# A change to a kernel

A Trainium2 kernel in Tile. Each change is traced through the code before it is run; then its result is given, and at the end why.

## The inputs

From the reference program:

~~~python
D_MODEL = 1024
BATCH = 1
SEQ = 512
DEPTH = 1
HEAD_DIM = 64
N_Q_HEADS = 8
N_KV_HEADS = 2
GQA_GROUP = N_Q_HEADS // N_KV_HEADS
D_ATTN = N_Q_HEADS * HEAD_DIM
D_KV = N_KV_HEADS * HEAD_DIM
N_CONV_GROUPS = 8
D_CONV = D_MODEL - D_ATTN
D_MIX = D_ATTN + D_CONV
D_IN = D_ATTN + 2 * D_KV + 3 * D_CONV
WINDOW = 128
BLOCK = 128
CONV_WIDTH = 3
D_FF = 2816
ROPE_THETA = 10000.0
EPS = 1e-6
N_MOD = 6
DEPTH_2 = 2
N_MIXERS = 2
CHUNK = 64
RMS_EPS = 1e-6
RWKV_HEAD = 64
RWKV_HEADS = D_MODEL // RWKV_HEAD
DECAY_LORA = max(32, int(round(1.8 * D_MODEL ** 0.5 / 32)) * 32)
A_LORA = max(32, int(round(1.8 * D_MODEL ** 0.5 / 32)) * 32)
GATE_LORA = max(32, int(round(0.6 * D_MODEL ** 0.8 / 32)) * 32)
GN_EPS = 64e-5
N_SHIFT_MIX = 6
SGU_BLOCK = 128
D_SGU = D_MODEL
SGU_GROUPS = 8
SGU_GROUP_DIM = D_SGU // SGU_GROUPS
LN_EPS = 1e-5
D_FF_2 = -(-8 * D_MODEL // (3 * 256)) * 256
N_A = (DEPTH_2 + 1) // N_MIXERS + (0 if N_MIXERS == 2 else 0)
N_B = DEPTH_2 // N_MIXERS
def setup_inputs(seed=0):
    out = dict(first_inputs(seed))
    for name, value in second_inputs(seed + 1).items():
        if name != "x":
            out[name + "_2"] = value
    return out
def setup_inputs(seed=0):
    import zlib
    import numpy as np
    out = dict(_drawn_inputs(seed))
    spreads = {}
    factors = {'attn_sinks': 3.502, 'ffn_conv_b': 6.948, 'sgu_b_in_2': 4.075, 'sgu_ln_b_2': 7.987}
    for name, (base, spread) in spreads.items():
        noise = np.random.default_rng([zlib.crc32(name.encode()), seed]).standard_normal(out[name].shape)
        drawn = base * np.exp(spread * noise) if base else spread * noise
        out[name] = __import__('jax').numpy.asarray(drawn.astype(out[name].dtype))
    for name, factor in factors.items():
        out[name] = (out[name] * factor).astype(out[name].dtype)
    return out
~~~

## The kernel

This version passes the check below. Parts that the changes do not touch are left out, as marked.

~~~python
import math
from contextlib import ExitStack
import numpy as np
import concourse.bass as bass
import concourse.tile as tile
from concourse import mybir
F32 = mybir.dt.float32
F32R = mybir.dt.float32r
I32 = mybir.dt.int32
AF = mybir.ActivationFunctionType
ALU = mybir.AluOpType
AX = mybir.AxisListType
P = 128
T = 512
NB = 4
D = 1024
KD = 8
FF = 2816
RE = math.exp(-0.5)
TWO_PI = 2.0 * math.pi
def _round_bits(v, bits):
    m, e = math.frexp(v)
    return math.ldexp(round(m * (1 << bits)) / (1 << bits), e)
CW1 = _round_bits(TWO_PI, 8)
# ... lines 25 to 39 stand in the diff
    c[:, C_ID : C_ID + P] = np.eye(P, dtype=np.float32)
    s, t = i[:, None], i[None, :]
    c[:, C_MRW : C_MRW + P] = s < t
    c[:, C_MRW + P : C_MRW + 2 * P] = s <= t
    c[:, C_MRW + 2 * P : C_MRW + 3 * P] = s <= t
    c[:, C_MAT : C_MAT + P] = np.where(t > s, 0.0, -1e30)
    c[:, C_MAT + P : C_MAT + 2 * P] = np.where(t <= s, 0.0, -1e30)
# ... lines 47 to 60 stand in the diff
     ("sgu_b_in_2", 16)],
]
COL = {}
for _t, _l in enumerate(ROWS):
    _o = 0
    for _n, _k in _l:
        COL[_n] = _t * P + _o
        _o += _k
def build(ctx, tc, I, out):
    nc = tc.nc
    V, S, G, TE = nc.vector, nc.scalar, nc.gpsimd, nc.tensor
    cst = ctx.enter_context(tc.tile_pool(name="cst", bufs=1))
    padp = ctx.enter_context(tc.tile_pool(name="padp", bufs=12))
    sml = ctx.enter_context(tc.tile_pool(name="sml", bufs=6))
    pmm = ctx.enter_context(tc.tile_pool(name="pmm", bufs=4, space=bass.MemoryType.PSUM))
# ... lines 76 to 86 stand in the diff
    def T2(name, dt=F32, shape=None):
        return reg["big"].tile(shape or [P, T], dt, tag="t", name=name)
    def PM(name, shape=None):
        return pmm.tile(shape or [P, T], F32, tag="mm", name=name)
    def PS(name, shape=None):
        return psm.tile(shape or [P, T], F32, tag="sm", name=name)
    def PQ(name, shape=None):
        return pqm.tile(shape or [P, T], F32, tag="pq", name=name)
# ... lines 95 to 118 stand in the diff
        return colsf[:, o : o + 1]
    def split(src, name):
        hi = T2(name + "h", F32R)
        lo = T2(name + "l", F32R)
        S.copy(hi, src)
        V.tensor_tensor(out=lo, in0=src, in1=hi, op=ALU.subtract)
        return hi, lo
    def wchunk(W, k0, nk, c0, ncol, name, rows=P):
        raw = reg["wp"].tile([P, nk, ncol], F32, tag="raw", name=name + "r", bufs=reg["raw"])
        w = max(ncol, P)
        hi = reg["wp"].tile([P, nk, w], F32R, tag="hi", name=name + "h")
        lo = reg["wp"].tile([P, nk, w], F32R, tag="lo", name=name + "l")
        if rows == P:
            src = W[k0 * P : (k0 + nk) * P, c0 : c0 + ncol].rearrange("(k p) c -> p k c", p=P)
            nc.sync.dma_start(out=raw, in_=src)
        else:
            nc.sync.dma_start(out=raw[:rows, 0, :], in_=W[k0 : k0 + rows, c0 : c0 + ncol])
        if w > ncol:
            G.memset(hi[:, :, ncol:].bitcast(F32), 0.0)
            G.memset(lo[:, :, ncol:].bitcast(F32), 0.0)
        S.copy(hi[:rows, :, :ncol], raw[:rows])
        V.tensor_tensor(out=lo[:rows, :, :ncol], in0=raw[:rows], in1=hi[:rows, :, :ncol], op=ALU.subtract)
        return hi, lo
    def dense(hs, W, c0, name, ncol=256, k0=0, swap=False):
        nk = len(hs)
        nm = max(1, ncol // P)
        if swap:
            pss = [PM(f"{name}p{m}", [P, 2, 256]) for m in range(2)]
        else:
            pss = [PM(f"{name}p{m}") for m in range(nm)]
        if swap:
            ws = [wchunk(W, k0 + kc, 4, c0, ncol, f"{name}w{kc}") for kc in range(0, nk, 4)]
            for b in range(NB):
                o = pss[b // 2][:, b % 2, :]
                bs = slice(b * P, (b + 1) * P)
                for k in range(nk):
                    hh, hl = hs[k]
                    wh, wl = ws[k // 4]
                    TE.matmul(o, hh[:, bs], wl[:, k % 4, :], start=k == 0, stop=False)
                    TE.matmul(o, hl[:, bs], wh[:, k % 4, :], start=False, stop=False)
                    TE.matmul(o, hh[:, bs], wh[:, k % 4, :], start=False, stop=k == nk - 1)
            return pss
        for kc in range(0, nk, 4):
            n = min(4, nk - kc)
            wh, wl = wchunk(W, k0 + kc, n, c0, ncol, f"{name}w{kc}")
            for m in range(nm):
                ms = slice(m * P, (m + 1) * P)
                for k in range(n):
                    hh, hl = hs[kc + k]
                    first, last = kc + k == 0, kc + k == nk - 1
                    TE.matmul(pss[m], wl[:, k, ms], hh, start=first, stop=False)
# ... lines 170 to 175 stand in the diff
        else:
            sq = T2("sq")
            S.activation(out=sq, in_=src, func=AF.Square)
            G.tensor_tensor(out=acc, in0=acc, in1=sq, op=ALU.add)
    def colsum(acc, name):
        ps = PS(name, [P, NB])
# ... lines 182 to 210 stand in the diff
                if kk == 0 and k == 0:
                    V.tensor_scalar(out=acc, in0=raw[:, k, :], scalar1=ck, scalar2=None, op0=ALU.mult)
                else:
                    V.scalar_tensor_tensor(out=acc, in0=raw[:, k, :], scalar=ck, in1=acc, op0=ALU.mult, op1=ALU.add)
        for q in range(4):
            TE.matmul(ps[:, q : q + 1], acc[:, q * P : (q + 1) * P], ones[:, 0:1], start=True, stop=True)
        V.tensor_tensor(out=modT[:, g * 4 : (g + 1) * 4], in0=ps, in1=colsf[:, COL["ada_b"] + 4 * g : COL["ada_b"] + 4 * g + 4], op=ALU.add)
    SH1, SC1, G1, SH2, SC2, G2 = range(6)
    def mod(i, k):
# ... lines 220 to 289 stand in the diff
        S.activation(out=xq, in_=ps, func=AF.Identity, bias=bias)
        rt = T2(name + "rt")
        for a in range(2):
            nc.scalar.dma_start(out=rt[64 * a : 64 * a + 32], in_=xq[64 * a + 32 : 64 * a + 64])
            nc.scalar.dma_start(out=rt[64 * a + 32 : 64 * a + 64], in_=xq[64 * a : 64 * a + 32])
        V.tensor_tensor(out=xq, in0=xq, in1=ctab, op=ALU.mult)
        G.tensor_tensor(out=rt, in0=rt, in1=stab, op=ALU.mult)
        V.tensor_tensor(out=xq, in0=xq, in1=rt, op=ALU.add)
        if scale:
# ... lines 299 to 309 stand in the diff
    S.activation(out=vT, in_=pss[1], func=AF.Identity, bias=col("b_in", 5))
    kd = []
    for g in range(2):
        t_ = T2(f"kd{g}")
        for a in range(2):
            nc.scalar.dma_start(out=t_[64 * a : 64 * a + 64], in_=kr[64 * g : 64 * g + 64])
        kd.append(t_)
    ps = PS("vtp", [P, NB, P])
    for b in range(NB):
        TE.transpose(ps[:, b, :], vT[:, b * P : (b + 1) * P], ident)
    vtok = T2("vtok", shape=[P, NB, P])
    S.copy(vtok, ps)
    sinkb = cst.tile([P, 8], F32, name="sinkb")
    nc.scalar.dma_start(out=sinkb, in_=I["attn_sinks"].to_broadcast([P, 8]))
    amask = con[:, C_MAT : C_MAT + 256]
    ssa = cst.tile([P, NB], F32, name="ssa")
    yat = []
    def attn_scores(n):
        nk = 256 if n else 128
# ... lines 329 to 331 left out
        for g in range(2):
            for a in range(2):
                sl = slice(64 * a, 64 * a + 64)
# ... lines 335 to 342 left out
        V.tensor_tensor(out=mx, in0=mx, in1=sinkb, op=ALU.max)
        nm = small(f"nm{n}", 8)
        V.tensor_scalar(out=nm, in0=mx, scalar1=-1.0, scalar2=None, op0=ALU.mult)
        es = small(f"es{n}", 8)
        V.tensor_tensor(out=es, in0=sinkb, in1=nm, op=ALU.add)
        S.activation(out=es, in_=es, func=AF.Exp)
# ... lines 349 to 351 left out
        V.tensor_tensor(out=den, in0=den, in1=es, op=ALU.add)
# ... lines 353 to 357 left out
        for hp in range(4):
# ... lines 359 to 369 left out
        V.tensor_tensor(out=y, in0=yp, in1=den.unsqueeze(2).to_broadcast([P, 8, 64]), op=ALU.mult)
        jk = T2("jk", shape=[P, 8, 64])
        S.activation(out=jk, in_=y, func=AF.Square, accum_out=ssa[:, n : n + 1])
        yat.append(y)
    def pad_tile(name, npad):
        t_ = padp.tile([P, 516], F32, tag="pad", name=name)
        if npad:
            G.memset(t_[:, 0:npad], 0.0)
        return t_
    cacc = T2("cacc")
    ycv = []
    st = None
    for cg in range(2):
        pss = dense(hs, w_in, 768 + cg * 256, f"gb{cg}")
        if cg == 0:
            st = attn_scores(0)
        else:
            attn_pv(*st)
            st = attn_scores(2)
        gbt = []
        for m in range(2):
# ... lines 391 to 397 stand in the diff
            st = attn_scores(1)
        else:
            attn_pv(*st)
            st = attn_scores(3)
        cv = []
        for m in range(2):
            j = 2 * cg + m
            pt = pad_tile(f"cp{j}", 2)
            V.scalar_tensor_tensor(out=pt[:, 2 : 2 + T], in0=pss[m], scalar=col("b_in", 14 + j), in1=gbt[m], op0=ALU.add, op1=ALU.mult)
            t_ = T2(f"cv{j}")
            V.tensor_scalar(out=t_, in0=pt[:, 2 : 2 + T], scalar1=col("conv_w", 8 + j), scalar2=None, op0=ALU.mult)
# ... lines 409 to 426 stand in the diff
    for b in range(NB):
        V.tensor_scalar(out=yat[b], in0=yat[b], scalar1=ra[:, b : b + 1], scalar2=None, op0=ALU.mult)
    for k in range(4):
        ps = PS(f"yatp{k}")
        for b in range(NB):
            TE.transpose(ps[:, b * P : (b + 1) * P], yat[b].rearrange("p a c -> p (a c)")[:, k * P : (k + 1) * P], ident)
# ... lines 433 to 466 stand in the diff
        t_ = T2(f"gt{f}")
        V.tensor_scalar(out=t_, in0=gp[:, 2 : 2 + T], scalar1=col("ffn_conv_w", 44 + f), scalar2=col("ffn_conv_b", f), op0=ALU.mult, op1=ALU.add)
        V.scalar_tensor_tensor(out=t_, in0=gp[:, 1 : 1 + T], scalar=col("ffn_conv_w", 22 + f), in1=t_, op0=ALU.mult, op1=ALU.add)
        V.scalar_tensor_tensor(out=t_, in0=gp[:, 0:T], scalar=col("ffn_conv_w", f), in1=t_, op0=ALU.mult, op1=ALU.add)
        S.activation(out=t_, in_=t_, func=AF.Silu)
        return t_
    def act_silu(ps, f):
# ... lines 474 to 507 stand in the diff
    ydr = nc.dram_tensor("yspill", (KD, P, T), F32).ap()
    gdr = nc.dram_tensor("gspill", (2, P, T), F32).ap()
    BS = 32
    NBK = P // BS
    NP_ = 16 * NBK
    dgt = nc.dram_tensor("dg", (4, NBK, 16, BS, BS), F32).ap()
    dtt = nc.dram_tensor("dt", (4, 2, NBK, 16, BS, BS), F32).ap()
    wr = I["rwkv_w_rkv_2"]
    nka = cst.tile([P, 8], F32, name="nka")
    V.tensor_scalar(out=nka, in0=colsf[:, COL["rwkv_k_a_2"] : COL["rwkv_k_a_2"] + 8], scalar1=-1.0, scalar2=1.0, op0=ALU.mult, op1=ALU.add)
    rks = cst.tile([P, 8, 2], F32, name="rks")
    for a in range(2):
        V.tensor_scalar(out=rks[:, :, a], in0=colsf[:, COL["rwkv_r_k_2"] : COL["rwkv_r_k_2"] + 8], scalar1=con[:, C_SEL + a : C_SEL + a + 1], scalar2=None, op0=ALU.mult)
    mnegs = cst.tile([P, 64], F32, name="mnegs")
    bons = cst.tile([P, 64], F32, name="bons")
    facs = cst.tile([P, 32], F32, name="facs")
# ... lines 524 to 526 left out
    rwa = rwx.enter_context(tc.tile_pool(name="rwa", bufs=1))
    inx = ExitStack()
    mxp = inx.enter_context(tc.tile_pool(name="mxp", bufs=1))
    reg["wp"] = inx.enter_context(tc.tile_pool(name="wpb", bufs=2))
    reg["raw"] = 3
    def R2(pool, tag, name, bufs=1, dt=F32, shape=None):
        return pool.tile(shape or [P, T], dt, tag=tag, name=name, bufs=bufs)
    def split_to(src, hi, lo, eng):
        S.copy(hi, src)
        eng.tensor_tensor(out=lo, in0=src, in1=hi, op=ALU.subtract)
# ... lines 537 to 539 left out
        t_ = R2(mxp, "xx", f"xx{k}", 8)
        G.tensor_tensor(out=t_, in0=hp_[k][:, 0:T], in1=hp_[k][:, 1 : 1 + T], op=ALU.subtract)
# ... lines 542 to 549 left out
    def kr_group(m_, w, g, dst, name):
        pss = dense(m_, w, g * 256, f"{name}{g}")
# ... lines 552 to 558 left out
    def prep(j, pool, sfx):
# ... lines 560 to 580 left out
        S.activation(out=sg[:, :, 1:], in_=v4(pw), func=AF.Sigmoid, bias=col("rwkv_w0_2", j))
        at = R2(rwa, "at", f"at{j}")
        pa = lora(1, ma, f"pa{j}")
        S.activation(out=at, in_=pa, func=AF.Sigmoid, bias=col("rwkv_a0_2", j))
        kk = R2(rwa, "kk", f"kk{j}")
        V.tensor_scalar(out=kk, in0=kj, scalar1=col("rwkv_k_k_2", j), scalar2=None, op0=ALU.mult)
        sq = R2(rwa, "sq", f"sq{j}")
        S.activation(out=sq, in_=kk, func=AF.Square)
# ... lines 589 to 592 left out
        V.tensor_tensor(out=dd, in0=sg, in1=sg[:, :, 64:65].to_broadcast([P, NB, 129]), op=ALU.subtract)
        e1 = pad5(f"e1{j}")
        e2 = pad5(f"e2{j}")
        S.activation(out=e1, in_=dd, func=AF.Exp, scale=-RE)
        S.activation(out=e2, in_=dd, func=AF.Exp, scale=RE)
        k2 = R2(rwa, "k2", f"k2{j}")
        V.tensor_scalar(out=k2, in0=at, scalar1=col("rwkv_k_a_2", j), scalar2=nka[:, j : j + 1], op0=ALU.mult, op1=ALU.add)
        V.tensor_tensor(out=k2, in0=k2, in1=kj, op=ALU.mult)
        V.tensor_tensor(out=at, in0=kk, in1=at, op=ALU.mult)
        rk = R2(rwa, "rk", f"rk{j}")
        V.tensor_tensor(out=rk, in0=rj, in1=k2, op=ALU.mult)
        ps = PQ(f"psn{j}", [P, 2, NB, 2])
# ... lines 605 to 609 left out
        V.tensor_scalar(out=mneg, in0=ps[:, 0].rearrange("p a b -> p (a b)"), scalar1=1e-24, scalar2=-1.0, op0=ALU.max, op1=ALU.mult)
# ... lines 611 to 615 left out
        be = R2(pool, "be" + sfx, f"be{j}", 4 if not sfx else 2, shape=[P, NB, P])
        kh = R2(pool, "kh" + sfx, f"kh{j}", 4 if not sfx else 2, shape=[P, NB, P])
        for hf in range(2):
            hs_ = slice(2 * hf, 2 * hf + 2)
            V.tensor_tensor(out=arl[hf][:, :, 0, :], in0=v4(kk)[:, hs_, :], in1=e1[:, hs_, 0:P], op=ALU.mult)
        V.tensor_tensor(out=be, in0=v4(at), in1=e2[:, :, 1:], op=ALU.mult)
        st.update(ar=arl, be=be, kh=kh, fac=facs[:, 4 * j : 4 * j + 4], mneg=mneg, bon=bon)
        pst[j] = st
        n2 = []
        for a in range(2):
            sl = slice(64 * a, 64 * a + 64)
# ... lines 627 to 633 left out
            for n in range(NBK):
                bs = slice(BS * n, BS * n + BS)
# ... lines 636 to 639 left out
        for hf in range(2):
            hs_ = slice(2 * hf, 2 * hf + 2)
            V.tensor_tensor(out=arl[hf][:, :, 1, :], in0=v4(rj)[:, hs_, :], in1=e1[:, hs_, 1:], op=ALU.mult)
        V.tensor_tensor(out=kh, in0=v4(k2), in1=e2[:, :, 1:], op=ALU.mult)
        V.tensor_tensor(out=st["fac"][:, 0:3], in0=e1[:, 0:3, P], in1=e2[:, 1:4, 0], op=ALU.mult)
# ... lines 645 to 664 left out
    def scatter(b):
        for q in range(4):
            for n in range(NBK):
                bs = slice(BS * n, BS * n + BS)
                for w in range(2):
                    nc.sync.dma_start(out=T32[q][w][bs, :, bs], in_=dtt[b][w, n, 4 * q : 4 * q + 4].rearrange("u s t -> s u t"))
    def lev(b):
        lm = con[:, C_LEV : C_LEV + P].bitcast(I32).unsqueeze(1).to_broadcast([P, NB, P])
        lo, hi = slice(0, 64), slice(64, 128)
        scatter(b)
        yield
        for q in range(4):
            st = pst[2 * b + q // 2]
            n2t = st["n2"][q % 2]
# ... lines 679 to 708 left out
    def chain(j):
# ... lines 710 to 718 left out
        def score_a(ch):
            AK = []
            for a in range(2):
                sl = slice(64 * a, 64 * a + 64)
# ... lines 723 to 737 left out
        for ch in range(NB):
# ... lines 739 to 741 left out
            nm = f"u{j}{ch}"
# ... lines 743 to 751 left out
            pu = PM(f"{nm}u", [P, P])
# ... lines 753 to 761 left out
            if ch < NB - 1:
# ... lines 763 to 766 left out
                for a in range(2):
                    sl = slice(64 * a, 64 * a + 64)
# ... lines 769 to 792 left out
        V.tensor_scalar(out=va, in0=mv[:, :, 1], scalar1=64e-5, scalar2=None, op0=ALU.add)
        rs = small(f"rs{j}", 8)
        G.tensor_tensor(out=rs, in0=va, in1=mhalf, op=ALU.pow)
        yield
        V.tensor_tensor(out=yv, in0=yv, in1=mv[:, :, 0:1].to_broadcast([P, 8, 64]), op=ALU.subtract)
        V.tensor_tensor(out=yv, in0=yv, in1=rs.unsqueeze(2).to_broadcast([P, 8, 64]), op=ALU.mult)
        G.tensor_tensor(out=Y, in0=Y, in1=gw.unsqueeze(1).to_broadcast([P, NB, P]), op=ALU.mult)
# ... lines 800 to 804 left out
        V.tensor_tensor(out=yv, in0=yv, in1=bv, op=ALU.add)
# ... lines 806 to 809 left out
        S.activation(out=yt_, in_=pt, func=AF.Identity, bias=col("rwkv_gn_b_2", j))
# ... lines 811 to 824 left out
    def mid(c, w, ncol, c0, name, m_):
        return dense(m_, w, c0, name, ncol=ncol)[0]
    m_ = mixed(3, "xw", G)
    pw = dense(m_, I["rwkv_w1_2"], 0, "lw", ncol=64)[0]
    t_ = R2(mxp, "ev", "tw", 2)
    S.activation(out=t_, in_=pw, func=AF.Tanh)
# ... lines 831 to 833 left out
    t_ = R2(mxp, "ev", "ta", 2)
# ... lines 835 to 839 left out
    def dense_rest():
# ... lines 841 to 845 left out
        for i_, (c0, nc_) in enumerate(((0, 128), (128, 32))):
# ... lines 847 to 852 left out
        for g in range(4):
            pss = dense(mv_, wr[2], g * 256, f"rv{g}", swap=True)
# ... lines 855 to 875 left out
    for q in range(2):
        V.tensor_copy(Xt[q], ident.unsqueeze(1).to_broadcast([P, NB, P]))
    St = [rwp.tile([P, P], F32, name=f"St{q}", bufs=1) for q in range(4)]
    for q in range(4):
        V.memset(St[q], 0.0)
    def ahead(b):
        p, sx = (rwp, "B") if b == 2 else (rwa, "")
        if b < 4:
            yield from prep(2 * b, p, sx)
            yield from prep(2 * b + 1, p, sx)
            yield from inv_blocks(b)
    run(lev(0), inv_blocks(1))
    for b in range(4):
        gs = [chain(2 * b), chain(2 * b + 1), ahead(b + 2)]
        if b + 1 < 4:
            gs.append(lev(b + 1))
        run(*gs)
    rwpx.close()
    rwx.close()
    open_region("c", NBIG)
    mg = []
    for i_ in range(2):
        t_ = T2(f"tg{i_}")
        nc.sync.dma_start(out=t_, in_=gdr[i_])
        mg.append(split(t_, f"mg{i_}"))
    ysp = []
    for j in range(KD):
        g2h, g2l = wchunk(I["rwkv_g2_2"], 0, 1, j * P, P, f"g2_{j}")
        g3h, g3l = wchunk(I["rwkv_g2_2"], 128, 1, j * P, P, f"g3_{j}", rows=32)
        pg = PM(f"pg{j}")
        for i_, (rows, wh, wl, mm) in enumerate(((128, g2h, g2l, mg[0]), (32, g3h, g3l, mg[1]))):
            TE.matmul(pg, wl[:rows, 0, :], mm[0][:rows], start=i_ == 0, stop=False)
            TE.matmul(pg, wh[:rows, 0, :], mm[1][:rows], start=False, stop=False)
            TE.matmul(pg, wh[:rows, 0, :], mm[0][:rows], start=False, stop=i_ == 1)
        yl = T2(f"yl{j}")
        nc.sync.dma_start(out=yl, in_=ydr[j])
        V.tensor_tensor(out=yl, in0=pg, in1=yl, op=ALU.mult)
        ysp.append(split(yl, f"yg{j}"))
    xT = []
    for k in range(KD):
        t_ = T2(f"xb{k}")
        nc.scalar.dma_start(out=t_, in_=xdr[k])
        xT.append(t_)
    def residual(hh, acc, i, nj, name):
        R = bcast(rstd(acc, D, 1e-6, name), name + "R")
        acc2 = T2(name + "a2")
# ... lines 922 to 926 left out
    def normed(acc, i, nj, name):
        R = bcast(rstd(acc, D, 1e-6, name), name + "R")
        o = []
        for k in range(KD):
            t_ = T2(f"{name}t{k}")
            V.scalar_tensor_tensor(out=t_, in0=xT[k], scalar=ng(i, nj, k), in1=R, op0=ALU.mult, op1=ALU.mult)
            o.append(split(t_, f"{name}s{k}"))
        return o
    def proj_out(ysp, W, name):
        hh = []
        acc = T2(name + "acc")
        for g in range(4):
            pss = dense(ysp, W, g * 256, f"{name}{g}")
            for m in range(2):
                k = 2 * g + m
                t_ = T2(f"{name}h{k}")
                S.copy(t_, pss[m])
                mmacc(acc, t_, k == 0)
                hh.append(t_)
        return hh, acc
    def ffn_block(acc, i, name):
# ... lines 948 to 960 stand in the diff
    acc = residual(hh, acc, 0, 1, "rr1")
    acc = ffn_block(acc, 0, "fa")
    hs = normed(acc, 1, 0, "sn")
    w_s = I["sgu_w_in_2"]
    wst_ = [T2(f"wst{q}", shape=[P, 4, P]) for q in range(2)]
    wsn = [T2(f"wsn{q}", shape=[P, 4, P]) for q in range(2)]
    for q in range(2):
        nc.scalar.dma_start(out=wsn[q], in_=I["sgu_ws_2"][q * 4 : (q + 1) * 4].rearrange("g i j -> i g j"))
        ps = PS(f"wsp{q}", [P, 4, P])
        for g in range(4):
            TE.transpose(ps[:, g, :], wsn[q][:, g, :], ident)
        S.copy(wst_[q], ps)
        G.memset(wst_[q][64:128, :, 0:64], 0.0)
# ... lines 974 to 983 left out
    for g in range(4):
        pss = dense(hs, w_s, 1024 + g * 256, f"sv{g}", swap=True)
# ... lines 986 to 995 left out
        V.bn_aggr(out=mv, in_=st6)
        V.tensor_scalar(out=mv[:, 1:2], in0=mv[:, 1:2], scalar1=1e-5, scalar2=None, op0=ALU.add)
        rs = small(f"lrs{b}", 1)
        G.tensor_tensor(out=rs, in0=mv[:, 1:2], in1=mhalf[:, 0:1], op=ALU.pow)
# ... lines 1000 to 1004 left out
    for g in range(4):
        pss = dense(hs, w_s, g * 256, f"su{g}")
# ... lines 1007 to 1010 left out
    ysp = []
    for g in range(8):
        ps = PS(f"sps{g}", [P, NB, P])
        for b in range(NB):
            TE.matmul(ps[:, b, :], vv[b][g // 4][:, (g % 4) * P : (g % 4 + 1) * P], wst_[g // 4][:, g % 4, :], start=True, stop=True)
        t_ = T2(f"sgt{g}", shape=[P, NB, P])
        V.tensor_tensor(out=t_, in0=ps, in1=bsb[g // 4][:, (g % 4) * P : (g % 4 + 1) * P].unsqueeze(1).to_broadcast([P, NB, P]), op=ALU.add)
        tf = t_.rearrange("p a b -> p (a b)")
        V.tensor_tensor(out=tf, in0=tf, in1=ut[g], op=ALU.mult)
        ysp.append(split(tf, f"sgs{g}"))
    hh, acc = proj_out(ysp, I["sgu_w_out_2"], "so")
    acc = residual(hh, acc, 1, 1, "sr1")
    acc = ffn_block(acc, 1, "fb")
# ... lines 1024 to 1040 left out
_KEEP = {"c", "positions", "attn_sinks", "rwkv_gn_w_2"}
def host_arrays(inputs):
    arrays = {}
    for name in _INS:
        a = np.ascontiguousarray(inputs[name])
        if a.dtype.kind in "iu":
            a = a.astype(np.int32)
        if a.ndim > 1 and a.shape[0] == 1 and name not in _KEEP:
            a = a[0]
        arrays[name] = np.ascontiguousarray(a)
    arrays["consts"] = make_consts()
    return arrays
def kernel(**inputs):
    import concourse.bacc as _bacc
    from concourse.bass_utils import run_bass_kernel_spmd as _run
    arrays = host_arrays(inputs)
# ... lines 1057 to 1063 stand in the diff
    return r.results[0]["out_0"].reshape(1, T, D)
~~~

## The check

Each version is built for the chip and then run in the instruction-level simulator with its race detector on. The run must end, and the outputs must be finite and agree with the reference within bounds. A version can fail by a data race, a semaphore race, a deadlock, NaN or inf, wrong values, a read of memory that it has not written, or a refusal by the build. The simulator fills memory that was never written with NaN and refuses most reads of bytes that still belong to an earlier tile. Tile gives a tile its slot at its first write; tiles of one tag take their slots in the order in which the code first writes them, while other ready work may be reordered; a deadlock over slots is found when the kernel is built.

## Change 1, to the kernel above

~~~diff
--- before.py
+++ after.py
@@ -25,15 +25,15 @@
 CW2 = _round_bits(TWO_PI - CW1, 9)
 CW3 = _round_bits(TWO_PI - CW1 - CW2, 9)
 CW4 = float(np.float32(TWO_PI - CW1 - CW2 - CW3))
-NBIG = 64
+NBIG = 47
 MAGIC = 1.5 * 2.0**23
 C_ID = 0
-C_MRW = 128
-C_MAT = 512
-C_INV = 768
-C_LEV = 776
-C_SEL = C_LEV + 128
-C_END = C_SEL + 8
+C_INV = 128
+C_SEL = 136
+C_MRW = 144
+C_MAT = C_MRW + 384
+C_LEV = C_MAT + 256
+C_END = C_LEV + 128
 def make_consts():
     c = np.zeros((P, C_END), np.float32)
     i = np.arange(P)
@@ -47,14 +47,17 @@
     half = 32
     inv = np.float32(10000.0) ** (-np.arange(0, half, dtype=np.float32) / np.float32(half))
     c[:, C_INV] = inv[i % half]
-    c[:, C_INV + 1] = np.where(i % 64 < 32, -1.0, 1.0)
+    cosine = i >= 64
+    c[:, C_INV + 1] = np.where(i < 32, -1.0, 1.0)
+    c[:, C_INV + 2] = np.where(cosine, 0.25, 0.0)
+    c[:, C_INV + 3] = np.where(cosine, math.pi / 2, 0.0)
     c[:, C_LEV : C_LEV + P] = ((s // 32) % 2 == 1) & (t // 32 == s // 32 - 1)
     c[:, C_SEL] = i < 64
     c[:, C_SEL + 1] = i >= 64
     return c
 ROWS = [
-    [("c", 8), ("norm1_g", 8), ("b_in", 18), ("conv_w", 12), ("out_norm_attn_g", 4),
-     ("out_norm_conv_g", 4), ("norm2_g", 8), ("ada_b", 48), ("final_norm_g", 8)],
+    [("ada_b", 48), ("norm1_g", 8), ("b_in", 18), ("conv_w", 12), ("out_norm_attn_g", 4),
+     ("out_norm_conv_g", 4), ("norm2_g", 8), ("final_norm_g", 8)],
     [("ffn_conv_w", 66), ("ffn_conv_b", 22)],
     [("norm_gains_2", 64), ("rwkv_mix_2", 48), ("rwkv_w0_2", 8), ("rwkv_a0_2", 8)],
     [("rwkv_k_k_2", 8), ("rwkv_k_a_2", 8), ("rwkv_r_k_2", 8), ("rwkv_gn_b_2", 8),
@@ -76,11 +79,11 @@
     psm = ctx.enter_context(tc.tile_pool(name="psm", bufs=3, space=bass.MemoryType.PSUM))
     pqm = ctx.enter_context(tc.tile_pool(name="pqm", bufs=1, space=bass.MemoryType.PSUM))
     reg = {}
-    def open_region(name, nbig, raw=4, hl=3):
+    def open_region(name, nbig, raw=4, hl=5):
         x = ExitStack()
         reg["x"] = x
-        reg["big"] = x.enter_context(tc.tile_pool(name=f"big{name}", bufs=nbig))
-        reg["wp"] = x.enter_context(tc.tile_pool(name=f"wp{name}", bufs=hl))
+        reg["big"] = x.enter_context(tc.tile_pool(name=f"big{name}", bufs=nbig, reuse_waits="tile"))
+        reg["wp"] = x.enter_context(tc.tile_pool(name=f"wp{name}", bufs=hl, reuse_waits="tile"))
         reg["raw"] = raw
     ctx.callback(lambda: reg["x"].close())
     open_region("a", NBIG)
@@ -95,24 +98,44 @@
     def small(name, n, bufs=None):
         return sml.tile([P, n], F32, tag=f"s{n}", name=name)
     con = cst.tile([P, C_END], F32, name="con")
-    nc.sync.dma_start(out=con, in_=I["consts"])
+    nc.sync.dma_start(out=con[:, 0:C_MRW], in_=I["consts"][:, 0:C_MRW])
     ident = con[:, C_ID : C_ID + P]
+    cst_ = cst.tile([8, P], F32, name="cstage")
+    nc.scalar.dma_start(out=cst_, in_=I["c"].flatten().rearrange("(n p) -> n p", p=P))
     ones = cst.tile([P, P], F32, name="ones")
     V.memset(ones, 1.0)
     mhalf = cst.tile([P, 8], F32, name="mhalf")
     V.memset(mhalf, -0.5)
+    xt = []
+    for b in range(NB):
+        row = []
+        for hf in range(2):
+            t_ = T2(f"xt{b}{hf}")
+            nc.sync.dma_start(out=t_, in_=I["x"][b * P : (b + 1) * P, hf * 512 : (hf + 1) * 512])
+            row.append(t_)
+        xt.append(row)
+    cact = cst.tile([P, 8], F32, name="cact")
+    ps = PS("ps_c", [P, 8])
+    TE.transpose(ps, cst_, ident[:8, :8])
+    S.activation(out=cact, in_=ps, func=AF.Silu)
     cols = cst.tile([P, 4, P], F32, name="cols")
-    stg = T2("stg", shape=[P, 4, P])
-    G.memset(stg, 0.0)
+    stg = []
+    posi = T2("posi", I32)
     for t, lst in enumerate(ROWS):
+        st_ = T2(f"stg{t}", shape=[P, P])
+        V.memset(st_, 0.0)
         o = 0
         for n, k in lst:
-            nc.scalar.dma_start(out=stg[o : o + k, t, :], in_=I[n].flatten().rearrange("(n p) -> n p", p=P))
+            nc.scalar.dma_start(out=st_[o : o + k, :], in_=I[n].flatten().rearrange("(n p) -> n p", p=P))
             o += k
-    ps = PS("ps_cols", [P, 4, P])
-    for t in range(4):
-        TE.transpose(ps[:, t, :], stg[:, t, :], ident)
-    V.tensor_copy(cols, ps)
+        stg.append(st_)
+        if t == 0:
+            nc.scalar.dma_start(out=posi, in_=I["positions"].to_broadcast([P, T]))
+            nc.scalar.dma_start(out=con[:, C_MRW:], in_=I["consts"][:, C_MRW:])
+    def load_cols(t):
+        ps = PQ(f"ps_cols{t}", [P, P])
+        TE.transpose(ps, stg[t], ident)
+        V.tensor_copy(cols[:, t, :], ps)
     colsf = cols.rearrange("p a b -> p (a b)")
     def col(name, i=0):
         o = COL[name] + i
@@ -170,6 +193,73 @@
                     TE.matmul(pss[m], wh[:, k, ms], hl, start=False, stop=False)
                     TE.matmul(pss[m], wh[:, k, ms], hh, start=False, stop=last)
         return pss
+    HALF = (slice(0, 256), slice(256, 512))
+    def dense_multi(specs, post, name, halves=False, pre=None):
+        pss = [[PM(f"{name}{i}p{m}") for m in range(2)] for i in range(len(specs))]
+        ws = {}
+        nk = len(specs[0][0])
+        def block(i, kc, sl):
+            hs, W, c0, k0 = specs[i]
+            n = min(4, nk - kc)
+            if (i, kc) not in ws:
+                ws[i, kc] = wchunk(W, k0 + kc, n, c0, 256, f"{name}w{i}{kc}")
+            wh, wl = ws[i, kc]
+            for m in range(2):
+                ms = slice(m * P, (m + 1) * P)
+                o = pss[i][m][:, sl]
+                for k in range(n):
+                    hh, hl = hs[kc + k]
+                    TE.matmul(o, wl[:, k, ms], hh[:, sl], start=kc + k == 0, stop=False)
+                    TE.matmul(o, wh[:, k, ms], hl[:, sl], start=False, stop=False)
+                    TE.matmul(o, wh[:, k, ms], hh[:, sl], start=False, stop=kc + k == nk - 1)
+                if kc + n == nk:
+                    post(i, m, pss[i][m], sl)
+        if halves:
+            for sl in HALF:
+                for i in range(len(specs)):
+                    for kc in range(0, nk, 4):
+                        block(i, kc, sl)
+        else:
+            for kc in range(0, nk, 4):
+                if pre:
+                    pre(kc)
+                for i in range(len(specs)):
+                    block(i, kc, slice(0, T))
+    class SumSq:
+        def __init__(self, name, n=KD):
+            self.name, self.n, self.acc, self.last = name, n, T2(name + "acc"), None
+        def add(self, k, src, sl):
+            if k == 0:
+                S.activation(out=self.acc[:, sl], in_=src[:, sl], func=AF.Square)
+                return
+            sq = T2("sq")
+            S.activation(out=sq[:, sl], in_=src[:, sl], func=AF.Square)
+            if k < self.n - 1:
+                G.tensor_tensor(out=self.acc[:, sl], in0=self.acc[:, sl], in1=sq[:, sl], op=ALU.add)
+            else:
+                self.last = sq
+        def total(self, sl):
+            w = (sl.stop - sl.start) // P
+            ps = PS(self.name + "s", [P, w])
+            for b in range(w):
+                bs = slice(sl.start + b * P, sl.start + (b + 1) * P)
+                TE.matmul(ps[:, b : b + 1], self.acc[:, bs], ones[:, 0:1], start=True, stop=False)
+                TE.matmul(ps[:, b : b + 1], self.last[:, bs], ones[:, 0:1], start=False, stop=True)
+            return ps
+        def rstd(self, sl, d, eps):
+            w = (sl.stop - sl.start) // P
+            v = small(self.name + "v", w)
+            V.tensor_scalar(out=v, in0=self.total(sl), scalar1=1.0 / d, scalar2=eps, op0=ALU.mult, op1=ALU.add)
+            return rpow(v, self.name + "r", w)
+    def bcast(r, name, w=NB):
+        R = PS(name, [P, w * P])
+        for b in range(w):
+            TE.matmul(R[:, b * P : (b + 1) * P], r[:, b : b + 1].to_broadcast([P, P]), ident, start=True, stop=True)
+        return R
+    def rpow(v, name, n=NB):
+        r = small(name, n)
+        G.tensor_tensor(out=r, in0=v, in1=mhalf[:, :n], op=ALU.pow)
+        return r
     def mmacc(acc, src, first, sq_eng=None):
         if first:
             S.activation(out=acc, in_=src, func=AF.Square)
@@ -182,29 +272,18 @@
         for b in range(NB):
             TE.matmul(ps[:, b : b + 1], acc[:, b * P : (b + 1) * P], ones[:, 0:1], start=True, stop=True)
         return ps
-    def rpow(v, name, n=NB):
-        r = small(name, n)
-        G.tensor_tensor(out=r, in0=v, in1=mhalf[:, :n], op=ALU.pow)
-        return r
     def rstd(acc, d, eps, name):
         ps = colsum(acc, name + "s")
         v = small(name + "v", NB)
         V.tensor_scalar(out=v, in0=ps, scalar1=1.0 / d, scalar2=eps, op0=ALU.mult, op1=ALU.add)
         return rpow(v, name + "r")
-    def bcast(r, name):
-        R = PS(name)
-        for b in range(NB):
-            TE.matmul(R[:, b * P : (b + 1) * P], r[:, b : b + 1].to_broadcast([P, P]), ident, start=True, stop=True)
-        return R
-    cact = cst.tile([P, 8], F32, name="cact")
-    S.activation(out=cact, in_=colsf[:, COL["c"] : COL["c"] + 8], func=AF.Silu)
     modT = cst.tile([P, 48], F32, name="modT")
     ada = I["ada_w"]
     def ada_chunk(g):
-        ps = PS(f"psada{g}", [P, 4])
-        acc = T2(f"adaacc{g}")
+        ps = PQ(f"psada{g}", [P, 4])
+        acc = reg["big"].tile([P, 512], F32, tag="adaacc", name=f"adaacc{g}", bufs=2)
         for kk in range(4):
-            raw = reg["wp"].tile([P, 2, 512], F32, tag="raw", name=f"ada{g}_{kk}", bufs=4)
+            raw = reg["big"].tile([P, 2, 512], F32, tag="ada", name=f"ada{g}_{kk}", bufs=3)
             nc.sync.dma_start(out=raw, in_=ada[kk * 256 : (kk + 1) * 256, g * 512 : (g + 1) * 512].rearrange("(k p) c -> p k c", p=P))
             for k in range(2):
                 ck = cact[:, kk * 2 + k : kk * 2 + k + 1]
@@ -220,70 +299,63 @@
         return modT[:, i * 8 + k : i * 8 + k + 1]
     gs1 = cst.tile([P, 8], F32, name="gs1")
     gs2 = cst.tile([P, 8], F32, name="gs2")
-    xt = []
-    for b in range(NB):
-        row = []
-        for hf in range(2):
-            t_ = T2(f"xt{b}{hf}")
-            nc.sync.dma_start(out=t_, in_=I["x"][b * P : (b + 1) * P, hf * 512 : (hf + 1) * 512])
-            row.append(t_)
-        xt.append(row)
-    for g in (2, 3, 0, 1):
-        ada_chunk(g)
     ss = small("ss", 8)
     for b in range(NB):
         for hf in range(2):
             junk = T2("junk")
             S.activation(out=junk, in_=xt[b][hf], func=AF.Square, accum_out=ss[:, hf * 4 + b : hf * 4 + b + 1])
-    v = small("xv", NB)
-    V.tensor_tensor(out=v, in0=ss[:, 0:4], in1=ss[:, 4:8], op=ALU.add)
-    V.tensor_scalar(out=v, in0=v, scalar1=1.0 / D, scalar2=1e-6, op0=ALU.mult, op1=ALU.add)
-    r = rpow(v, "xr")
     xT = []
     for k in range(KD):
         ps = PS(f"xtp{k}")
         for b in range(NB):
             TE.transpose(ps[:, b * P : (b + 1) * P], xt[b][k // 4][:, (k % 4) * P : (k % 4 + 1) * P], ident)
         t_ = T2(f"x{k}")
-        V.tensor_copy(t_, ps)
+        if k % 2:
+            V.tensor_copy(t_, ps)
+        else:
+            S.copy(t_, ps)
         xT.append(t_)
-    R = bcast(r, "R1")
-    V.scalar_tensor_tensor(out=gs1, in0=modT[:, 8:16], scalar=1.0, in1=colsf[:, COL["norm1_g"] : COL["norm1_g"] + 8], op0=ALU.add, op1=ALU.mult)
-    def modsplit(xk, R, s, sh, name):
-        t_ = T2(name + "t")
-        V.tensor_tensor(out=t_, in0=xk, in1=R, op=ALU.mult)
-        V.tensor_scalar(out=t_, in0=t_, scalar1=s, scalar2=sh, op0=ALU.mult, op1=ALU.add)
-        return split(t_, name)
-    hs = [modsplit(xT[k], R, gs1[:, k : k + 1], mod(SH1, k), f"h1_{k}") for k in range(KD)]
-    posi = T2("posi", I32)
-    nc.scalar.dma_start(out=posi, in_=I["positions"].to_broadcast([P, T]))
-    posf = T2("posf")
-    G.tensor_copy(posf, posi)
-    ang = T2("ang")
-    G.tensor_scalar(out=ang, in0=posf, scalar1=con[:, C_INV : C_INV + 1], scalar2=None, op0=ALU.mult)
-    tabs = {}
-    for nm, off in (("cos", 0.25), ("sin", 0.0)):
-        n_ = T2("rn" + nm)
-        t_ = T2("rt" + nm)
-        u_ = T2("ru" + nm)
-        G.tensor_scalar(out=n_, in0=ang, scalar1=1.0 / TWO_PI, scalar2=off, op0=ALU.mult, op1=ALU.add)
-        G.tensor_scalar(out=n_, in0=n_, scalar1=MAGIC, scalar2=None, op0=ALU.add)
-        G.tensor_scalar(out=n_, in0=n_, scalar1=-MAGIC, scalar2=None, op0=ALU.add)
-        src = ang
-        for cw in (CW1, CW2, CW3, CW4):
-            G.tensor_scalar(out=u_, in0=n_, scalar1=cw, scalar2=None, op0=ALU.mult)
-            G.tensor_tensor(out=t_, in0=src, in1=u_, op=ALU.subtract)
-            src = t_
-        if off:
-            G.tensor_scalar(out=t_, in0=t_, scalar1=math.pi / 2, scalar2=None, op0=ALU.add)
-        G.tensor_scalar(out=t_, in0=t_, scalar1=3.1415925, scalar2=-3.1415925, op0=ALU.min, op1=ALU.max)
-        tb = T2("tab" + nm)
-        if off:
-            S.activation(out=tb, in_=t_, func=AF.Sin)
-        else:
-            S.activation(out=tb, in_=t_, func=AF.Sin, scale=con[:, C_INV + 1 : C_INV + 2])
-        tabs[nm] = tb
-    ctab, stab = tabs["cos"], tabs["sin"]
+    v = small("xv", NB)
+    V.tensor_tensor(out=v, in0=ss[:, 0:4], in1=ss[:, 4:8], op=ALU.add)
+    V.tensor_scalar(out=v, in0=v, scalar1=1.0 / D, scalar2=1e-6, op0=ALU.mult, op1=ALU.add)
+    R = bcast(rpow(v, "xr"), "R1")
+    xn = [T2(f"xn{k}") for k in range(KD)]
+    def affine_split(src, s, sh, hi, lo, sl, eng, name):
+        t_ = T2(name)
+        S.activation(out=hi[:, sl], in_=src[:, sl], func=AF.Identity, scale=s, bias=sh)
+        V.tensor_scalar(out=t_[:, sl], in0=src[:, sl], scalar1=s, scalar2=sh, op0=ALU.mult, op1=ALU.add)
+        eng.tensor_tensor(out=lo[:, sl], in0=t_[:, sl], in1=hi[:, sl], op=ALU.subtract)
+    ALL = slice(0, T)
+    load_cols(0)
+    hs = []
+    for q in range(2):
+        ada_chunk(2 + q)
+        ada_chunk(q)
+        for k in range(4 * q, 4 * q + 4):
+            V.tensor_tensor(out=xn[k], in0=xT[k], in1=R, op=ALU.mult)
+        qs = slice(4 * q, 4 * q + 4)
+        V.scalar_tensor_tensor(out=gs1[:, qs], in0=modT[:, 8 + 4 * q : 12 + 4 * q], scalar=1.0, in1=colsf[:, COL["norm1_g"] + 4 * q : COL["norm1_g"] + 4 * q + 4], op0=ALU.add, op1=ALU.mult)
+        for k in range(4 * q, 4 * q + 4):
+            hi, lo = T2(f"h1_{k}h", F32R), T2(f"h1_{k}l", F32R)
+            affine_split(xn[k], gs1[:, k : k + 1], mod(SH1, k), hi, lo, ALL, G if k % 2 else V, f"h1_{k}t")
+            hs.append((hi, lo))
+    ang, n_, t_, u_ = [reg["big"].tile([P, T], F32, tag="rope", name=f"rope{i}", bufs=4) for i in range(4)]
+    G.tensor_copy(ang, posi)
+    G.tensor_tensor(out=ang, in0=ang, in1=con[:, C_INV : C_INV + 1].to_broadcast([P, T]), op=ALU.mult)
+    G.tensor_scalar(out=n_, in0=ang, scalar1=1.0 / TWO_PI, scalar2=con[:, C_INV + 2 : C_INV + 3], op0=ALU.mult, op1=ALU.add)
+    G.tensor_scalar(out=n_, in0=n_, scalar1=MAGIC, scalar2=-MAGIC, op0=ALU.add, op1=ALU.add)
+    src = ang
+    for cw in (CW1, CW2, CW3, CW4):
+        G.tensor_scalar(out=u_, in0=n_, scalar1=cw, scalar2=None, op0=ALU.mult)
+        G.tensor_tensor(out=t_, in0=src, in1=u_, op=ALU.subtract)
+        src = t_
+    G.tensor_tensor(out=t_, in0=t_, in1=con[:, C_INV + 3 : C_INV + 4].to_broadcast([P, T]), op=ALU.add)
+    G.tensor_scalar(out=t_, in0=t_, scalar1=3.1415925, scalar2=-3.1415925, op0=ALU.min, op1=ALU.max)
+    S.activation(out=n_, in_=t_, func=AF.Sin, scale=con[:, C_INV + 1 : C_INV + 2])
+    stab, ctab = ang, u_
+    for a in range(2):
+        nc.scalar.dma_start(out=stab[64 * a : 64 * a + 64], in_=n_[0:64])
+        nc.scalar.dma_start(out=ctab[64 * a : 64 * a + 64], in_=n_[64:128])
     w_in = I["w_in"]
     def rope(ps, bias, name, scale=None):
         xq = T2(name + "x")
@@ -299,11 +371,9 @@
             V.tensor_scalar(out=xq, in0=xq, scalar1=scale, scalar2=None, op0=ALU.mult)
         return xq
     qT = []
-    for g in range(2):
-        pss = dense(hs, w_in, g * 256, f"q{g}")
-        for m in range(2):
-            qT.append(rope(pss[m], col("b_in", 2 * g + m), f"q{2 * g + m}"))
-    ada_chunk(4)
+    dense_multi([(hs, w_in, 0, 0), (hs, w_in, 256, 0)], lambda i, m, ps, sl: qT.append(rope(ps, col("b_in", 2 * i + m), f"q{2 * i + m}")), "q")
+    for t in range(1, 4):
+        load_cols(t)
     pss = dense(hs, w_in, 512, "kv")
     kr = rope(pss[0], col("b_in", 4), "k", 0.125)
     vT = T2("vT")
@@ -391,7 +461,6 @@
             t_ = T2(f"gb{cg}{m}")
             S.activation(out=t_, in_=pss[m], func=AF.Identity, bias=col("b_in", 6 + 2 * cg + m))
             gbt.append(t_)
-        ada_chunk(5 + cg * 3)
         pss = dense(hs, w_in, 1792 + cg * 256, f"xs{cg}")
         if cg == 0:
             attn_pv(*st)
@@ -409,18 +478,14 @@
             V.scalar_tensor_tensor(out=t_, in0=pt[:, 1 : 1 + T], scalar=col("conv_w", 4 + j), in1=t_, op0=ALU.mult, op1=ALU.add)
             V.scalar_tensor_tensor(out=t_, in0=pt[:, 0:T], scalar=col("conv_w", j), in1=t_, op0=ALU.mult, op1=ALU.add)
             cv.append(t_)
-        ada_chunk(6 + cg * 3)
         pss = dense(hs, w_in, 1280 + cg * 256, f"gc{cg}")
+        ada_chunk(4 + cg)
         for m in range(2):
             j = 2 * cg + m
             V.scalar_tensor_tensor(out=cv[m], in0=pss[m], scalar=col("b_in", 10 + j), in1=cv[m], op0=ALU.add, op1=ALU.mult)
             mmacc(cacc, cv[m], j == 0)
             ycv.append(cv[m])
-        ada_chunk(7 + cg * 3)
     attn_pv(*st)
-    ada_chunk(11)
-    V.scalar_tensor_tensor(out=gs2, in0=modT[:, 32:40], scalar=1.0, in1=colsf[:, COL["norm2_g"] : COL["norm2_g"] + 8], op0=ALU.add, op1=ALU.mult)
-    rc = rstd(cacc, 512, 1e-6, "rc")
     V.tensor_scalar(out=ssa, in0=ssa, scalar1=1.0 / 512, scalar2=1e-6, op0=ALU.mult, op1=ALU.add)
     ra = rpow(ssa, "ra")
     ysp = []
@@ -433,34 +498,58 @@
         t_ = T2(f"yan{k}")
         V.tensor_scalar(out=t_, in0=ps, scalar1=col("out_norm_attn_g", k), scalar2=None, op0=ALU.mult)
         ysp.append(split(t_, f"ya{k}"))
-    R = bcast(rc, "Rc")
-    for k in range(4):
-        V.scalar_tensor_tensor(out=ycv[k], in0=ycv[k], scalar=col("out_norm_conv_g", k), in1=R, op0=ALU.mult, op1=ALU.mult)
-        ysp.append(split(ycv[k], f"yc{k}"))
-    acc = T2("acc2")
-    for g in range(4):
-        pss = dense(ysp, I["w_o"], g * 256, f"wo{g}")
-        for m in range(2):
-            k = 2 * g + m
-            V.scalar_tensor_tensor(out=xT[k], in0=pss[m], scalar=mod(G1, k), in1=xT[k], op0=ALU.mult, op1=ALU.add)
-            mmacc(acc, xT[k], k == 0)
-    R = bcast(rstd(acc, D, 1e-6, "r2"), "R2")
-    hs = [modsplit(xT[k], R, gs2[:, k : k + 1], mod(SH2, k), f"h2_{k}") for k in range(KD)]
-    FSPLIT = [(0, 12), (12, 22)]
-    def ffn(hs, Wg, go, Wu, uo, Wd, act, post, name):
+    ysp += [None] * 4
+    def conv_norm(kc):
+        if kc:
+            R = bcast(rstd(cacc, 512, 1e-6, "rc"), "Rc")
+            for k in range(4):
+                V.scalar_tensor_tensor(out=ycv[k], in0=ycv[k], scalar=col("out_norm_conv_g", k), in1=R, op0=ALU.mult, op1=ALU.mult)
+                ysp[4 + k] = split(ycv[k], f"yc{k}")
+    sum2 = SumSq("n2")
+    def wo_post(k, ps, sl):
+        V.scalar_tensor_tensor(out=xT[k][:, sl], in0=ps[:, sl], scalar=mod(G1, k), in1=xT[k][:, sl], op0=ALU.mult, op1=ALU.add)
+        sum2.add(k, xT[k], sl)
+    dense_multi([(ysp, I["w_o"], g * 256, 0) for g in range(2)], lambda i, m, ps, sl: wo_post(2 * i + m, ps, sl), "wo", pre=conv_norm)
+    for g in (8, 6, 9, 7):
+        ada_chunk(g)
+    V.scalar_tensor_tensor(out=gs2, in0=modT[:, 32:40], scalar=1.0, in1=colsf[:, COL["norm2_g"] : COL["norm2_g"] + 8], op0=ALU.add, op1=ALU.mult)
+    hs = [(T2(f"h2_{k}h", F32R), T2(f"h2_{k}l", F32R)) for k in range(KD)]
+    def wo_half(i, m, ps, sl):
+        k = 4 + 2 * i + m
+        wo_post(k, ps, sl)
+        if k == KD - 1:
+            R = bcast(sum2.rstd(sl, D, 1e-6), "R2", 2)
+            for k in range(KD):
+                t_ = T2(f"n2t{k}")
+                V.tensor_tensor(out=t_[:, sl], in0=xT[k][:, sl], in1=R, op=ALU.mult)
+                affine_split(t_, gs2[:, k : k + 1], mod(SH2, k), *hs[k], sl, G if k % 2 else V, f"h2_{k}t")
+    dense_multi([(ysp, I["w_o"], g * 256, 0) for g in (2, 3)], wo_half, "wp", halves=True)
+    FSPLIT = [(0, 8), (8, 16), (16, 22)]
+    def ffn(hs, Wg, go, Wu, uo, Wd, act, post, name, mid=None):
         for hf, (f0, f1) in enumerate(FSPLIT):
             fs = []
             for f in range(f0, f1, 2):
-                pg = dense(hs, Wg, go + f * P, f"{name}g{f}")
-                gt = [act(pg[m], f + m) for m in range(2)]
-                pu = dense(hs, Wu, uo + f * P, f"{name}u{f}")
-                for m in range(2):
-                    V.tensor_tensor(out=gt[m], in0=pu[m], in1=gt[m], op=ALU.mult)
-                    fs.append(split(gt[m], f"{name}f{f + m}"))
-            for g in range(4):
-                pss = dense(fs, Wd, g * 256, f"{name}d{hf}{g}", k0=f0)
-                for m in range(2):
-                    post(hf, 2 * g + m, pss[m])
+                gt = []
+                def ev(i, m, ps, sl):
+                    if sl.stop < T:
+                        return
+                    if i == 0:
+                        gt.append(act(ps, f + m))
+                    else:
+                        V.tensor_tensor(out=gt[m], in0=ps, in1=gt[m], op=ALU.mult)
+                        fs.append(split(gt[m], f"{name}f{f + m}"))
+                if f == 0:
+                    dense_multi([(hs, Wg, go, 0), (hs, Wu, uo, 0)], ev, f"{name}a", halves=True)
+                else:
+                    dense_multi([(hs, Wg, go + f * P, 0)], ev, f"{name}g{f}")
+                    dense_multi([(hs, Wu, uo + f * P, 0)], lambda i, m, ps, sl: ev(1, m, ps, sl), f"{name}u{f}")
+                if mid:
+                    mid(f)
+            last = hf == len(FSPLIT) - 1
+            for g in range(2 if last else 4):
+                dense_multi([(fs, Wd, g * 256, f0)], lambda i, m, ps, sl: post(hf, 2 * g + m, ps, sl), f"{name}d{hf}{g}")
+            if last:
+                dense_multi([(fs, Wd, g * 256, f0) for g in (2, 3)], lambda i, m, ps, sl: post(hf, 4 + 2 * i + m, ps, sl), f"{name}e", halves=True)
     def act_conv(ps, f):
         gp = pad_tile(f"gp{f}", 2)
         S.copy(gp[:, 2 : 2 + T], ps)
@@ -474,34 +563,44 @@
         t_ = T2(f"gs{f}")
         S.activation(out=t_, in_=ps, func=AF.Silu)
         return t_
-    acc = T2("acc3")
-    acc2 = T2("acc4")
-    def post1(hf, k, ps):
-        V.scalar_tensor_tensor(out=xT[k], in0=ps, scalar=mod(G2, k), in1=xT[k], op0=ALU.mult, op1=ALU.add)
-        if hf:
-            mmacc(acc, xT[k], k == 0)
-            t_ = T2("xg")
-            V.tensor_scalar(out=t_, in0=xT[k], scalar1=col("final_norm_g", k), scalar2=None, op0=ALU.mult)
-            mmacc(acc2, t_, k == 0)
-    ffn(hs, I["w_up"], 0, I["w_up"], FF, I["w_down"], act_conv, post1, "f1")
-    rf = rstd(acc, D, 1e-6, "rf")
-    s2 = colsum(acc2, "rh")
-    v = small("rhv", NB)
-    V.tensor_tensor(out=v, in0=s2, in1=rf, op=ALU.mult)
-    V.tensor_tensor(out=v, in0=v, in1=rf, op=ALU.mult)
-    V.tensor_scalar(out=v, in0=v, scalar1=1.0 / D, scalar2=1e-6, op0=ALU.mult, op1=ALU.add)
-    rh = rpow(v, "rh")
-    Rf = bcast(rf, "Rf")
-    Rh = bcast(rh, "Rh")
+    sumf, sumg = SumSq("nf"), SumSq("ng")
     ng = lambda i, j, k: col("norm_gains_2", (i * 4 + j) * 8 + k)
     xdr = nc.dram_tensor("xspill", (KD, P, T), F32).ap()
     hp_ = []
+    fgg = cst.tile([P, 8], F32, name="fgg")
+    V.tensor_tensor(out=fgg, in0=colsf[:, COL["final_norm_g"] : COL["final_norm_g"] + 8], in1=colsf[:, COL["norm_gains_2"] : COL["norm_gains_2"] + 8], op=ALU.mult)
+    rfs = []
+    def post1(hf, k, ps, sl):
+        V.scalar_tensor_tensor(out=xT[k][:, sl], in0=ps[:, sl], scalar=mod(G2, k), in1=xT[k][:, sl], op0=ALU.mult, op1=ALU.add)
+        if hf < 2:
+            return
+        sumf.add(k, xT[k], sl)
+        t_ = T2("xg")
+        V.tensor_scalar(out=t_[:, sl], in0=xT[k][:, sl], scalar1=col("final_norm_g", k), scalar2=None, op0=ALU.mult)
+        sumg.add(k, t_, sl)
+        if k < KD - 1:
+            return
+        rf = sumf.rstd(sl, D, 1e-6)
+        rfs.append(rf)
+        v = small("rhv", 2)
+        V.tensor_tensor(out=v, in0=sumg.total(sl), in1=rf, op=ALU.mult)
+        V.tensor_tensor(out=v, in0=v, in1=rf, op=ALU.mult)
+        V.tensor_scalar(out=v, in0=v, scalar1=1.0 / D, scalar2=1e-6, op0=ALU.mult, op1=ALU.add)
+        rh = rpow(v, "rh", 2)
+        rr = small("rfh", 2)
+        G.tensor_tensor(out=rr, in0=rf, in1=rh, op=ALU.mult)
+        R = bcast(rr, "Rfh", 2)
+        for k in range(KD):
+            if sl.start == 0:
+                hp_.append(pad_tile(f"hp{k}", 1))
+            V.scalar_tensor_tensor(out=hp_[k][:, 1 + sl.start : 1 + sl.stop], in0=xT[k][:, sl], scalar=fgg[:, k : k + 1], in1=R, op0=ALU.mult, op1=ALU.mult)
+    ffn(hs, I["w_up"], 0, I["w_up"], FF, I["w_down"], act_conv, post1, "f1", mid=lambda f: ada_chunk(9 + f // 2) if f in (2, 4) else None)
+    for i_, sl in enumerate(HALF):
+        Rf = bcast(rfs[i_], f"Rf{i_}", 2)
+        for k in range(KD):
+            V.scalar_tensor_tensor(out=xT[k][:, sl], in0=xT[k][:, sl], scalar=col("final_norm_g", k), in1=Rf, op0=ALU.mult, op1=ALU.mult)
     for k in range(KD):
-        V.scalar_tensor_tensor(out=xT[k], in0=xT[k], scalar=col("final_norm_g", k), in1=Rf, op0=ALU.mult, op1=ALU.mult)
-        t_ = pad_tile(f"hp{k}", 1)
-        V.scalar_tensor_tensor(out=t_[:, 1 : 1 + T], in0=xT[k], scalar=ng(0, 0, k), in1=Rh, op0=ALU.mult, op1=ALU.mult)
         nc.scalar.dma_start(out=xdr[k], in_=xT[k])
-        hp_.append(t_)
     kdr = nc.dram_tensor("kspill", (KD, P, T), F32).ap()
     rdr = nc.dram_tensor("rspill", (KD, P, T), F32).ap()
     vdr = nc.dram_tensor("vspill", (P, NB, D), F32).ap()
@@ -948,13 +1047,14 @@
         hs = normed(acc, i, 2, name + "n")
         hh = [None] * KD
         acc = T2(name + "acc")
-        def post(hf, k, ps):
+        def post(hf, k, ps, sl):
             if hf == 0:
                 hh[k] = T2(f"{name}h{k}")
                 S.copy(hh[k], ps)
             else:
-                V.tensor_tensor(out=hh[k], in0=ps, in1=hh[k], op=ALU.add)
-                mmacc(acc, hh[k], k == 0)
+                V.tensor_tensor(out=hh[k][:, sl], in0=ps[:, sl], in1=hh[k][:, sl], op=ALU.add)
+                if hf == 2 and sl.stop == T:
+                    mmacc(acc, hh[k], k == 0)
         ffn(hs, I["ffn_w_gate_2"][i], 0, I["ffn_w_up_2"][i], 0, I["ffn_w_down_2"][i], act_silu, post, name)
         return residual(hh, acc, i, 3, name + "r")
     hh, acc = proj_out(ysp, I["rwkv_w_o_2"], "ro")
@@ -1057,7 +1157,7 @@
     nc = _bacc.Bacc("TRN2", target_bir_lowering=False, num_devices=1)
     aps = {n: nc.dram_tensor(f"in_{n}", a.shape, mybir.dt.from_np(a.dtype), kind="ExternalInput").ap() for n, a in arrays.items()}
     out = nc.dram_tensor("out_0", (T, D), F32, kind="ExternalOutput").ap()
-    with tile.TileContext(nc) as tc:
+    with tile.TileContext(nc, schedule_with_timeline_sim=True) as tc:
         with ExitStack() as ctx:
             build(ctx, tc, aps, out)
     r = _run(nc, [{f"in_{n}": a for n, a in arrays.items()}], core_ids=[0])
~~~

### Trace

1. The hunks in order:
   - Constants: `NBIG` goes from 64 to 47, and the offsets in `con` are repacked with `C_END` = 912.
   - `ROWS`: "c" leaves row 0.
   - `open_region`: `hl=5`, plus `reuse_waits="tile"` on both pools.
   - Preamble: split `con` load, `cstage`, early `xt`, four `stg` tiles, `load_cols`.
   - New `dense_multi`, `SumSq`, `bcast` with width, and `rpow` moved up.
   - `ada_chunk`: PSUM tag `pq`, new tags `ada` (3 x 4096 B) and `adaacc` (2 x 2048 B).
   - `hs` built by `affine_split`; one merged sine/cosine chain in tag `rope` (4 slots).
   - q projection by `dense_multi`; `ada_chunk` calls moved.
   - Output projection `wo` in two passes, the second by column halves.
   - `FSPLIT` becomes (0,8), (8,16), (16,22); `ffn`, `post1` and the `ffn_block` `post` take `sl`.
   - `schedule_with_timeline_sim=True`.

2. Column constants. Row 0 now holds 48+8+18+12+4+4+8+8 = 110 rows, under 128. "c" is read instead from `cst_`, written by its DMA before `TE.transpose(ps, cst_, ident[:8, :8])`. `load_cols(0)` precedes `ada_chunk(2)`, which reads `ada_b`. The first printed users of rows 1 to 3 come after `load_cols(t)` for 1 to 3, so those bytes are written first.

3. Modulation chunks. `modT` columns 8..15 (SC1) come from chunks 2 and 3, and columns 0..7 from chunks 0 and 1. Trip q=0 runs chunks 2 and 0 and reads columns 8:12 and 0:4. Trip q=1 runs 3 and 1. G1 needs 4 and 5, run at `ada_chunk(4 + cg)`. `gs2` needs 8 and 9, and SH2 needs 6 and 7, all run in `(8, 6, 9, 7)`. G2 needs 10 and 11, and `mid` gives 9+1 and 9+2 at f=2 and f=4, before the first `post1`. Every column is written before its read.

4. Rope. Partitions below 64 hold sine and those above hold cosine. `stab, ctab = ang, u_` reuse tiles whose last readers are earlier in the chain. Both 64-row halves of each table are filled by the four DMAs. The sign column is -1 for i<32 and 1 elsewhere, so the cosine half keeps its sign.

5. PSUM in the halved matmuls. Could the second half's `start` clear an open group? The PSUM page of the Trainium skill says `first_mm` clears the bits of the whole bank on the written quadrants. In `dense_multi` with `halves`, `sl` is the outer loop, so `pss[i][m]` closes its left group at `kc + k == nk - 1` before the right group opens, and different (i, m) pairs are different tiles. In `SumSq.total` each column's start and stop are adjacent. No two groups of one bank are open together.

6. Operands. `V.tensor_tensor(out=xn[k], in0=xT[k], in1=R` takes one PSUM input, as do `wo_post` and the `R2` multiply. The `G` operations added take SBUF tiles only. `SumSq.last` is set at k=7 for each half, just before that half's `total`. These are legal.

7. Weight slots. With `halves`, chunks stay live over both halves: two specs times two `kc` is four `hi` and four `lo`, against 5. For the last down projection `nk` = 6, again two chunks per spec. PSUM tag `mm` needs four tiles and has four. These fit.

8. SBUF in region "a", in bytes per partition. `t`: 47 x 2048 = 96256. `ada`, `adaacc`, `rope`: 12288 + 4096 + 8192. `raw`: 16384. `hi` and `lo`: 40960. With `padp`, 12 x 2080 = 24960, this is 203136. The printed `cst` tiles come to about 7.9 KB and the `sml` tags to about 0.8 KB, giving roughly 211800 against about 212,800. It fits on the printed lines; left-out `cst` tiles could use some of the remaining 1 KB or so.

9. Slots of tag `t`, first model's FFN in region "a". Live: `xT` 8, `hs` 16, `fs` 16, `gt` 2, a total of 42. There is no `hh` there, since `post1` adds into `xT`. This is under 47. Attention's own tiles are partly left out, so that peak cannot be formed.

10. Slots of tag `t` in region "c", `ffn_block`, hf=0. `open_region("c", NBIG)` gives 47. `hs = normed(...)` returns 8 splits, 16 tiles, all read by gate and up matmuls until f=20. `xT` (tiles `xb{k}`) is 8, needed again by `residual`. After f=6, `fs` holds 8 splits, 16 tiles: 40 live. The down projection then writes `hh[0]` to `hh[7]`. `hh[6]` is the 47th. Does `hh[7]`, the 48th, block? Its copy follows the m=1 matmuls of g=3, the last readers of `fs`, so `fs` slots free without it. This trip goes through.

11. Same block, hf=1 (f = 8, 10, 12, 14). Now `hh` is live for good: `hh[k]` is read by the later `post` and by `residual`. The base is 16 + 8 + 8 = 32.
   - After f=8: `fs` 4 tiles, 36 live.
   - After f=12: `fs` 12 tiles, 44 live.
   - At f=14: `gt.append(act(ps, f + m))` takes two, 46 live. `split(gt[0], ...)` writes `hi`, the 47th, by `S.copy(hi, src)`. Then `V.tensor_tensor(out=lo, in0=src, in1=hi...` needs a 48th.

12. Can any of the 47 be released first? `gt[0]` is `src` of that very `lo`. `gt[1]` has yet to be split. The twelve `fs` tiles are read through g=3 of the down projection, and every g needs all eight splits in its accumulation. `hs` is read by f=16..20, whose gate outputs are new `t` tiles first written after this `lo`. `hh` and `xT` wait for `residual`. None can go before `lo` is written, and `lo` has no slot. Reordering ready work does not help, because tiles of one tag are first written in code order, and `reuse_waits="tile"` adds no slot.

13. Is the `xT` count safe, given that lines 922 to 926 are left out? The old split had 16+8+8 plus 20 in its second part, 52 under 64, with `gt` to spare; its first part peaked at about 55. The reduction to 47 is what removes the slack.

14. Weighing. The FFN of the second model needs 48 `t` slots in the middle third and has 47, on every schedule, and the cycle is found at build time. The SBUF sum is close but fits on what is printed, and the arithmetic, PSUM and column orders close. The forecast is a deadlock over slots of tag `t` in `ffn_block`.

Verdict before the run: it deadlocks (chance of passing: 8 in 100).

### Result

The version deadlocked.

~~~text
DeadlockException: Deadlock detected!
Tile faf14l_11813 (needed by I-11815, InstTensorTensor from kernel.py::147) is waiting for a slot of tag 't' of pool 'bigc' (bufs=47); all of that tag's slots are held by faf10h_11536, faf10l_11537, faf11h_11553, faf11l_11554, faf12h_11674, faf12l_11675, faf13h_11691, faf13l_11692, faf14h_11812, faf8h_11398, faf8l_11399, faf9h_11415, faf9l_11416, fah0_11067, fah1_11081, fah2_11133, fah3_11147, fah4_11199, fah5_11213, fah6_11265, fah7_11279, fans0h_10322, fans0l_10323, fans1h_10328, fans1l_10329, fans2h_10334, fans2l_10335, fans3h_10340, fans3l_10341, fans4h_10346, fans4l_10347, fans5h_10352, f [cut]
Tile fad13w04h_12058 (needed by I-12061, InstTensorCopy from kernel.py::162) is waiting for a slot of tag 'hi' of pool 'wpc' (bufs=5); all of that tag's slots are held by fad10w04h_11866, fad11w04h_11930, fad12w00h_11964, fad12w04h_11994, fad13w00h_12028.
Tile fad120p0_11961 (needed by I-11969, InstMatmult from kernel.py::212) is waiting for a slot of tag 'mm' of pool 'pmm' (bufs=4); all of that tag's slots are held by fad100p0_11833, fad100p1_11834, fad110p0_11897, fad110p1_11898.
Tile fau16w04r_12187 (needed by I-12190, InstDMACopy from kernel.py::156) is waiting for a slot of tag 'raw' of pool 'wpc' (bufs=4); all of that tag's slots are held by fad13w04r_12057, fag16w00r_12091, fag16w04r_12121, fau16w00r_12157.
If the tiles on a line above must be live at the same time, raise bufs= for their tag or give some of them another tag.
  line 1160, in kernel: with tile.TileContext(nc, schedule_with_timeline_sim=True) as tc:
~~~

## Trying a fix

Steps 11 and 12 found this: `faf14l` is the 48th tile of tag `t` in `bigc`, bufs=47. Region "c" needs more slots. Raising only its count uses bytes that `ada`, `adaacc` and `rope` take in "a" alone; raising `NBIG` would overfill "a".

~~~diff
--- before.py
+++ after.py
@@ -992,5 +992,5 @@
     rwpx.close()
     rwx.close()
-    open_region("c", NBIG)
+    open_region("c", NBIG + 9)
     mg = []
     for i_ in range(2):
~~~

The middle third peaks at 49: a base of 32, fourteen `fs` tiles, `gt[1]` and its new pair. Fifty-six slots cover it. The printed pools of region "c" then total 196992 bytes per partition, the same as before the change and below region "a". The `hi`, `mm` and `raw` lines of the message should clear with it. The left-out gating lines and wrong values hidden behind the deadlock remain the risk. Chance of passing: 80 in 100.

The patched version passed the check.

The run confirms the cause and that 56 slots are enough in region "c"; the patched version was not run on a chip. Within the check, the patch cures the fault. It gives up nine slots, 18432 bytes per partition, of the cut to 47, in region "c" only. `NBIG`, `FSPLIT` and `hl=5` stay. A tag of its own with eight slots for `hh` would be another place to mend, which no run tested.

## Why change 1 failed

`lo` in `split` needs a slot while its source `gt[0]` must stay live until `lo` has read it. Before the change, 64 slots protected these lines: the block held about 55 tiles in the first part of the old `FSPLIT` and about 50 in the second.

On a chip. The build stops while the instructions are being ordered, so no program exists and nothing reaches a chip.

The trace in hindsight. The forecast was right. Steps 11 and 12 decided it: 32 + 12 + 2 + 1 = 47, and the next tile is the one that blocks.

Three counts are off without changing a finding. Step 9, "a total of 42", adds 16 split tiles to two `gt` tiles; the last split needs 8 + 16 + 17 = 41. Step 13, "52 under 64", still counts the sixteen `hs` tiles after the last split, but their last readers are the up matmuls of f=20, before it. The old second part peaked at about 50, when 32 + 16 `fs` + 2 `gt` tiles were live. Step 14, "needs 48", stops at the tile that blocks; the full need of that third is 49.

Step 13 rests partly on the left-out body of `residual`. Steps 8 and 9 left open whether region "a" fits in SBUF and slots; the patched version keeps its 47, so both close. Its pass also closes the PSUM, column and rope doubts of steps 2 to 7 within the check.

To carry over. When a change lowers `bufs` of a shared tag, recount the live tiles in every region that uses the constant, up to each first write of a tile of that tag. Where a loop is split into parts, count each part, with the partial results that it already holds.
